# A change to a kernel

A Trainium2 kernel in raw Bass. Each change is traced through the code before it is run; then its result is given, and at the end why.

## The inputs

From the reference program:

~~~python
D_MODEL = 1024
BATCH = 1
SEQ = 1024
DEPTH = 1
CHUNK = 64
S5_WIDTH = 512
S5_GROUP = 16
S5_GROUPS = S5_WIDTH // S5_GROUP
S5_STATE = 64
CONV_WIDTH = 512
CONV_K = 3
ATTN_HEADS = 8
HEAD_DIM = 64
ATTN_WIDTH = ATTN_HEADS * HEAD_DIM
Q_BLOCK = 128
N_BRANCH = 3
MIX_WIDTH = S5_WIDTH + CONV_WIDTH + ATTN_WIDTH
D_FF = 4 * D_MODEL
IN_WIDTH = S5_WIDTH + 3 * CONV_WIDTH + 3 * ATTN_WIDTH + ATTN_HEADS + N_BRANCH * D_MODEL
EPS = 1e-6
NEG_INF = -1e30
ATTN_HEADS_PER_GROUP = 8
DILATED_GROUPS = ((128, 1), (512, 4), (2048, 16))
N_DIL = len(DILATED_GROUPS)
ATTN_WIDTH_2 = ATTN_HEADS_PER_GROUP * HEAD_DIM
ROPE_DIM = HEAD_DIM // 4
ROPE_THETA = 500000.0
BLK = 128
SGU_CHUNK = 128
SGU_GROUPS = 8
SGU_WIDTH = D_MODEL // 2
SGU_GROUP_DIM = SGU_WIDTH // SGU_GROUPS
D_FF_2 = -(-8 * D_MODEL // (3 * 256)) * 256
QKV_COLS = 3 * N_DIL * ATTN_WIDTH_2
IN_COLS = QKV_COLS + 2 * SGU_WIDTH + 2 * D_MODEL
_drawn_inputs = setup_inputs
def setup_inputs(seed=0):
    out = dict(first_inputs(seed))
    for name, value in second_inputs(seed + 1).items():
        if name != "x":
            out[name + "_2"] = value
    return out
def setup_inputs(seed=0):
    import zlib
    import numpy as np
    out = dict(_drawn_inputs(seed))
    spreads = {}
    factors = {'b_gate': 8.0,
     's5_a_re': 64.0,
     's5_a_im': 112.008,
     's5_log_dt': 111.328,
     's5_b_re': 200.0,
     's5_b_im': 200.0,
     's5_c_re': 200.0,
     's5_c_im': 200.0,
     'norm1_g_2': 8.0,
     'sgu_ln_g_2': 61.824,
     'sgu_ln_b_2': 57.939,
     'b_spatial_2': 2.683,
     'norm2_g_2': 25.042,
     'final_g_2': 23.98}
    for name, (base, spread) in spreads.items():
        noise = np.random.default_rng([zlib.crc32(name.encode()), seed]).standard_normal(out[name].shape)
        drawn = base * np.exp(spread * noise) if base else spread * noise
        out[name] = __import__('jax').numpy.asarray(drawn.astype(out[name].dtype))
    for name, factor in factors.items():
        out[name] = (out[name] * factor).astype(out[name].dtype)
    return out
~~~

## The kernel

This version passes the check below. Parts that the changes do not touch are left out, as marked.

~~~python
from contextlib import ExitStack
import concourse.bass as bass
from concourse import mybir
F32 = mybir.dt.float32
F32R = mybir.dt.float32r
I32 = mybir.dt.int32
ALU = mybir.AluOpType
ACT = mybir.ActivationFunctionType
AX = mybir.AxisListType.X
P = 128
L = 1024
D = 1024
KT = D // P
HALF = 512
EPS = 1e-6
# ... lines 16 to 19 left out
DFF = 4 * D
O_U, O_X, O_B, O_C = 0, 512, 1024, 1536
O_Q, O_K, O_V, O_F, O_G = 2048, 2560, 3072, 3584, 3592
DFF2 = 2816
NDIL = 3
O2_QKV, O2_U, O2_V, O2_GA, O2_GB = 0, 4608, 5120, 5632, 6656
SC, NC = 8, 128
GB = 8
V_NORM = 0
V_BG = 7 * KT
# ... lines 30 to 46 left out
    def __init__(self, sem):
        self.sem, self.n = sem, 0
    def take(self, n):
        base = self.n
        self.n += n
        return base
def hybrid_kernel(nc, A, out, upto=99):
    ctx = ExitStack()
    with ctx:
        def sb(name, shape, dt=F32, at=ctx):
            return at.enter_context(nc.sbuf_tensor(name, shape, dt))
        def sig(name):
            return Signal(ctx.enter_context(nc.semaphore(name)))
        ps = ctx.enter_context(nc.psum_tensor("ps", [P, 8, HALF], F32))
        scratch = {n: nc.dram_tensor(n, s, F32).ap() for n, s in (
            ("x_keep", [P, KT, L]), ("y_keep", [3, P, 4, L]), ("dil_keep", [NDIL, L, HEADS, HD + 2]))}
# ... lines 63 to 67 left out
        ones = cst[:, 4 * P:5 * P]
# ... lines 69 to 74 left out
        rstd = sb("rstd", [P, L])
        bf = sb("bf", [P, 1])
        raw = [sb(f"raw{j}", [P, UNIT]) for j in range(2)]
# ... lines 78 to 83 stand in the diff
            at = ExitStack()
            made = [sb(n, s, d, at) for n, s, d in items]
            at.close()
            return made
# ... lines 88 to 106 left out
        at_big = ExitStack()
        big = sb("big", [P, KT, L], F32, at_big)
# ... lines 109 to 117 stand in the diff
        at_big.close()
        (COSR, SINR, Q2, K2, V2, rt, rp, PB2, PT2, OS, mx2) = phase([
# ... lines 120 to 134 left out
        s_hi, s_lo, s_begun = sig("unit_hi_ready"), sig("unit_lo_ready"), sig("unit_begun")
        pe_a, pe_b = sig("pe_tile_a"), sig("pe_tile_b")
        dve_a, dve_b, act_a, act_b = sig("dve_took_a"), sig("dve_took_b"), sig("act_took_a"), sig("act_took_b")
        dv, ac, po, pe_s = sig("dve_step"), sig("act_step"), sig("pool_step"), sig("pe_step")
        d_in, d_in2 = sig("loaded"), sig("loaded_more")
        d_out, d_out_pool = sig("stored"), sig("stored_by_gpsimd")
        d_const, d_vec = sig("constants_loaded"), sig("vectors_loaded")
        def unit_no(c, i=None, per=2):
            return c, i, per
        def upto_unit(u, off):
            c, i, per = u
            return c + off if i is None else per * i + (c + off)
        def load_unit(sp, u, src, shape):
            c, i, per = u
            if c >= 2:
# ... lines 150 to 158 stand in the diff
            if c >= 2:
                act.wait_ge(s_begun.sem, upto_unit(u, 0))
            nc.scalar.activation(whi[c % 2][:, :], raw[c % 2][:, :], ACT.Copy).then_inc(s_hi.sem, 1)
        def split_lo(pool, u):
            c, i, per = u
            if c >= N_UNITS and i is None:
                return
            pool.wait_ge(s_hi.sem, upto_unit(u, 1))
            nc.gpsimd.tensor_tensor(wlo[c % 2][:, :], raw[c % 2][:, :], whi[c % 2][:, :].bitcast(F32),
                                    ALU.subtract).then_inc(s_lo.sem, 1)
# ... lines 169 to 176 left out
        def unit_view(c, ks):
            cols = 1024 if ks == 4 else UNIT
            hi_lo = [w[c % 2][:, 0:cols].rearrange("p (k n) -> p k n", k=ks) for w in (whi, wlo)]
            return lambda a, k, lo, n: hi_lo[a][:, k, lo:lo + n]
        def feature_tiles(pe, u, ks, src, bank, waits, ready):
            w = unit_view(u[0], ks)
            pe.wait_ge(s_lo.sem, upto_unit(u, 1))
            for n in range(4):
                m, half = n // 2, n % 2
                for s, v in waits(n):
# ... lines 187 to 192 stand in the diff
            def __init__(self):
# ... lines 194 to 208 stand in the diff
            return b
        class LoadX(Stage):
            def __init__(self):
                super().__init__()
                self.a, self.da = pe_a.take(16), dve_a.take(16)
                self.i = (d_in.take(64), d_in2.take(64))
            def act(self, e):
                for t in range(8):
                    if t >= 2:
                        e.wait_ge(pe_a.sem, self.a + 2 * (t - 1))
                    e.dma_start(sq[:, t % 2, :], A["x"][0, t * P:(t + 1) * P, :]).then_inc((d_in, d_in2)[t % 2].sem, 16)
# ... lines 220 to 232 left out
            def dve(self, e):
                for n in range(16):
                    t, q = n // 2, n % 2
                    e.wait_ge(pe_a.sem, self.a + n + 1)
                    nc.vector.tensor_copy(big[:, 4 * q:4 * q + 4, t * P:(t + 1) * P],
                                          ps[:, n % 4, :].rearrange("p (k t) -> p k t", k=4)).then_inc(dve_a.sem, 1)
        class Vectors(Stage):
            def __init__(self):
                super().__init__()
                self.p, self.d = pe_s.take(1), dv.take(1)
            def pe(self, e):
                self.begin(e)
                e.wait_ge(d_vec.sem, 16 * 10)
                nc.tensor.transpose(ps[:, 4, 0:V_N], ht[0:V_N, 0, 0:P], ident[0:V_N, 0:V_N]).then_inc(pe_s.sem, 1)
            def dve(self, e):
# ... lines 248 to 348 stand in the diff
                d_out.take(16)
            def act(self, e):
# ... lines 351 to 369 stand in the diff
                                                   in1=rstd[:, :], op0=ALU.mult, op1=ALU.mult).then_inc(dv.sem, 1)
                for n in range(16):
                    e.wait_ge(pe_a.sem, self.a + n + 1)
# ... lines 373 to 379 stand in the diff
                    t, q = n // 2, n % 2
                    if n >= 4:
                        e.wait_ge(dve_a.sem, self.da + n - 3)
                    for j in range(4):
                        last = nc.tensor.transpose(ps[:, n % 4, j * P:(j + 1) * P],
# ... lines 385 to 429 stand in the diff
            def __init__(self, w_in, gate_col, w_branch, bias):
                super().__init__()
                self.w_in, self.gate_col, self.wb, self.bias = w_in, gate_col, w_branch, bias
                nb = self.nb = len(w_branch)
                self.u = take_units(8 * nb)
                self.a, self.b = pe_a.take(16 * nb), pe_b.take(16 * nb)
# ... lines 436 to 443 stand in the diff
                return 8 * i + (self.d[b] + (n - 3 if b == 1 else 2 * n - 6))
            def sp(self, e):
# ... lines 446 to 450 left out
            def act(self, e):
                self.begin(e)
                for b in range(self.nb):
# ... lines 454 to 465 stand in the diff
                            nc.scalar.activation(bcur[:, :], vecs[:, bass.ds(2 * i + (self.bias + 8 * b), 2)],
                                                 ACT.Copy).then_inc(ac.sem, 1)
                        split_hi(e, unit_no(self.u + 8 * b + 1, i))
                        for n in range(4):
                            if n == 0 and self.bias is not None:
                                e.wait_ge(ac.sem, i + (self.ac + self.per * b + 5))
# ... lines 472 to 475 left out
                            else:
                                nc.scalar.activation(
                                    gate[:, n, :], ps[:, n, :], ACT.Sigmoid,
# ... lines 479 to 496 stand in the diff
                            e.wait_ge(act_a.sem, 4 * i + (self.aa + 16 * b + n + 1))
                            e.wait_ge(pe_b.sem, 4 * i + (self.b + 16 * b + n + 1))
# ... lines 499 to 501 left out
                            else:
                                nc.vector.tensor_tensor(gate[:, n, :], gate[:, n, :], ps[:, 4 + n, :],
                                                        ALU.mult).then_inc(dv.sem, 1)
# ... lines 505 to 521 stand in the diff
                self.u = take_units(n * (self.g + 1))
# ... lines 523 to 528 stand in the diff
                return [unit_no(first + j, i, per) for j in range(self.g + 1)]
            def slots(self, e, ups, down):
# ... lines 531 to 533 left out
                with e.Fori(0, pairs) as i:
                    for c in range(2):
                        us = self.units_of(c, i)
                        ups(c + 1, i, us[:-1])
                        down(c, i, us[-1])
                for c in range(2 * pairs, n):
                    us = self.units_of(c, None)
# ... lines 541 to 546 left out
            def at(base, step, c, i):
                return base + step * c if i is None else 2 * step * i + (base + step * c)
            def sp(self, e):
                def col(c, i):
                    return 256 * c if i is None else e.snap(512 * i + 256 * c)
                def ups(c, i, us):
                    for w, u in zip(self.ups, us):
                        load_unit(e, u, w[:, bass.ds(col(c, i), 256)].rearrange("(k p) n -> p k n", p=P), (KT, 256))
# ... lines 555 to 560 stand in the diff
                    split_hi(e, (us[0][0] + 1,) + us[0][1:])
                    for n in range(4):
                        if not (i is None and c == 0):
                            e.wait_ge(dv.sem, self.at(self.d, 8, c - 1, i) + (2 * n + 1))
                        e.wait_ge(pe_a.sem, self.at(self.a, 4 * self.g, c, i) + (n + 1))
                        nc.scalar.activation(fr[:, n, :], ps[:, n, :], ACT.Relu if self.g == 1 else ACT.Silu
                                             ).then_inc(act_a.sem, 1)
                    if self.g == 2:
                        split_hi(e, (us[1][0] + 1,) + us[1][1:])
                def down(c, i, u):
# ... lines 571 to 580 stand in the diff
                        e.wait_ge(dv.sem, self.at(self.d, 8, c, i) + (2 * n + 2))
                        nc.gpsimd.tensor_tensor(f_lo[:, c % 2, n // 2, (n % 2) * HALF:(n % 2 + 1) * HALF],
                                                fv[:, n % 2, :],
                                                f_hi[:, c % 2, n // 2, (n % 2) * HALF:(n % 2 + 1) * HALF].bitcast(F32),
                                                ALU.subtract).then_inc(po.sem, 1)
                def down(c, i, u):
                    split_lo(e, (u[0] + 1,) + u[1:])
                self.slots(e, ups, down)
            def dve(self, e):
                self.begin(e)
                def ups(c, i, us):
# ... lines 592 to 604 left out
                def down(c, i, u):
                    for t in range(16):
                        m, half = t // 2, t % 2
                        e.wait_ge(pe_b.sem, self.at(self.b, 16, c, i) + (t + 1))
                        e.wait_ge(dve_b.sem, self.at(self.db, 16, c, i) + (t - 15))
                        dst = big[:, m, half * HALF:(half + 1) * HALF]
# ... lines 611 to 624 stand in the diff
                    w = unit_view(u[0], 2)
                    e.wait_ge(s_lo.sem, upto_unit(u, 1))
                    e.wait_ge(po.sem, self.at(self.o, 4, c, i) + 5)
                    for t in range(16):
                        m, half = t // 2, t % 2
                        e.wait_ge(dve_b.sem, self.at(self.db, 16, c, i) + (t - 3))
# ... lines 631 to 642 left out
            def __init__(self):
                super().__init__()
                self.u = take_units(2)
                self.a, self.aa = pe_a.take(16), act_a.take(16)
                self.out = d_out.take(64)
# ... lines 648 to 722 left out
                    e.dma_start(scratch["y_keep"][0, :, f, :], YA[:, :]).then_inc(d_out.sem, 16)
# ... lines 724 to 966 left out
            def __init__(self):
                super().__init__()
                self.u = take_units(6)
                self.a, self.aa = pe_a.take(24), act_a.take(8)
                self.d = dv.take(1 + 2 * 14)
                self.out = d_out.take(16)
# ... lines 973 to 989 left out
                e.dma_start(scratch["y_keep"][1], cacc[:, :, :]).then_inc(d_out.sem, 16)
            def pool(self, e):
                for k in range(6):
                    split_lo(e, unit_no(self.u + k + 1))
# ... lines 994 to 1019 left out
            def pe(self, e):
                self.begin(e)
                for j in range(2):
                    feature_tiles(e, unit_no(self.u + 3 * j), KT, H, 0,
                                  lambda n: [(dv, self.d + 1 + 14 * (j - 1) + 7 * (n // 2 + 1))] if j else [], pe_a)
                    feature_tiles(e, unit_no(self.u + 3 * j + 1), KT, H, 4, lambda n: [], pe_a)
                    feature_tiles(e, unit_no(self.u + 3 * j + 2), KT, H, 0,
                                  lambda n: [(act_a, self.aa + 4 * j + n + 1)], pe_a)
        class Decay(Stage):
            def __init__(self):
                super().__init__()
                self.u = take_units(1)
                self.a, self.d, self.c = pe_a.take(2), dv.take(6), ac.take(3)
# ... lines 1033 to 1044 left out
            def pool(self, e):
                split_lo(e, unit_no(self.u + 1))
# ... lines 1047 to 1063 left out
            def pe(self, e):
                self.begin(e)
                u = unit_no(self.u)
                w = unit_view(u[0], KT)
                e.wait_ge(s_lo.sem, upto_unit(u, 1))
                for half in range(2):
                    mm3(ps[:, half, :], lambda a, k: w(a, k, 0, P),
                        lambda b, k: H[b][:, k, half * HALF:(half + 1) * HALF], KT, half == 0).then_inc(pe_a.sem, 1)
# ... lines 1072 to 1102 left out
                    e.dma_start(scratch["y_keep"][2], Yc[:, :, :]).then_inc(d_out.sem, 16)
            def pool(self, e):
                for k in range(3):
                    split_lo(e, unit_no(self.u + k + 1))
# ... lines 1107 to 1203 left out
        class Rope(Stage):
            def __init__(self):
                super().__init__()
                self.i, self.d, self.c = d_in.take(16), dv.take(10), ac.take(3)
# ... lines 1208 to 1215 left out
            def dve(self, e):
# ... lines 1217 to 1231 left out
                step(nc.vector.tensor_scalar(ang, ang, 3.1415925, -3.1415925, ALU.min, ALU.max))
                e.wait_ge(ac.sem, self.c + 2)
# ... lines 1234 to 1241 stand in the diff
                self.a, self.da = pe_a.take(16 + 8), dve_a.take(16 + 8)
                self.b, self.db = pe_b.take(8), dve_b.take(8)
                self.p, self.d, self.c = pe_s.take(8), dv.take(32 + 8), ac.take(8)
                d_out_pool.take(16 * 8)
            def sp(self, e):
                for k in range(3):
# ... lines 1248 to 1259 stand in the diff
                        last = nc.scalar.activation(
                            PB2[:, b % 2, h, lo:256],
# ... lines 1262 to 1264 left out
            def pool(self, e):
# ... lines 1266 to 1268 left out
                for b in range(8):
                    e.wait_ge(dv.sem, self.d + 32 + b + 1)
# ... lines 1271 to 1277 stand in the diff
                        j, half = n // 2, n % 2
# ... lines 1279 to 1311 left out
                for b in range(8):
# ... lines 1313 to 1324 left out
                    e.wait_ge(pe_s.sem, self.p + b + 1)
# ... lines 1326 to 1333 stand in the diff
                w = unit_view(u[0], KT)
                e.wait_ge(s_lo.sem, upto_unit(u, 1))
# ... lines 1336 to 1382 left out
            def __init__(self):
                super().__init__()
                self.i = (d_in.take(64), d_in2.take(64))
                self.d, self.c = dv.take(8 * 16), ac.take(8)
                self.a, self.da = pe_a.take(8), dve_a.take(8)
                d_out.take(16)
# ... lines 1389 to 1398 left out
                e.dma_start(scratch["y_keep"][0], Yd[:, :, :]).then_inc(d_out.sem, 16)
# ... lines 1400 to 1483 left out
                e.dma_start(scratch["y_keep"][1], gu[:, :, :]).then_inc(d_out.sem, 16)
            def pool(self, e):
                for k in range(4):
                    split_lo(e, unit_no(self.u + k + 1))
# ... lines 1488 to 1547 left out
        w_branch = A["w_branch"][0]
        stages = []
        def add(stage, stores=True):
            if isinstance(stage, S5):
                stage.close()
# ... lines 1553 to 1558 stand in the diff
        add(Norm(V_NORM))
        add(S5())
        add(Conv())
# ... lines 1562 to 1587 stand in the diff
        def _(sp):
            sp.dma_start(cst[:, :], A["constants"]).then_inc(d_const.sem, 16)
            for n, name in enumerate(("g_pre_mix", "g_post_mix", "g_pre_mlp", "g_post_mlp", "norm1_g_2", "norm2_g_2",
                                      "final_g_2")):
                v = A[name].rearrange("(k p) -> k p", p=P) if len(A[name].shape) == 1 else A[name][0].rearrange("(k p) -> k p", p=P)
                sp.dma_start(ht[8 * n:8 * n + 8, 0, 0:P], v).then_inc(d_vec.sem, 16)
# ... lines 1594 to 1655 left out
~~~

## The check

Each version is built for the chip and then run in the instruction-level simulator with its race detector on. The run must end, and the outputs must be finite and agree with the reference within bounds. A version can fail by a data race, a semaphore race, a deadlock, NaN or inf, wrong values, a read of memory that it has not written, or a refusal by the build. The simulator fills memory that was never written with NaN and refuses most reads of bytes that still belong to an earlier tile. The race detector takes semaphore waits and drains, with what follows from them, as order. Queue order serves between TensorE's matmuls and transposes, except in the row-tile case below; on another engine it does not order a compute instruction's write after an earlier compute instruction's read, whatever the distance. It also counts as data races, when nothing orders them, two engines on one PSUM bank and 32-partition quadrant, reads included; two matmuls from different row tiles of one tiling mode into one bank and quadrant; and two Pool instructions in which different Q7 cores both read or both write the same 16 partitions, the cores being counted from each operand's start partition. A wait on an engine's compute instruction covers its earlier compute instructions. Most reads of SBUF or PSUM bytes last written under another tensor's name are refused, padding included.

## Change 1, to the kernel above

~~~diff
--- before.py
+++ after.py
@@ -78,6 +78,8 @@
         whi = [sb(f"whi{j}", [P, UNIT], F32R) for j in range(2)]
         wlo = [sb(f"wlo{j}", [P, UNIT], F32R) for j in range(2)]
         h_hi = sb("h_hi", [P, KT, L], F32R)
+        with ExitStack() as at_low:
+            xh = sb("xh", [P, KT, L], F32, at_low)
         h_lo = sb("h_lo", [P, KT, L], F32R)
         H = (h_hi, h_lo)
         def phase(items):
@@ -109,9 +111,8 @@
         (y_hi, y_lo, yt, gate, bcur) = phase([
             ("y_hi", [P, 4, L], F32R), ("y_lo", [P, 4, L], F32R),
             ("yt", [P, 2, L], F32), ("gate", [P, 4, HALF], F32), ("bcur", [P, 2], F32)])
-        (xr, sq, ssp, ht) = phase([
-            ("xr", [P, KT, L], F32), ("sq", [P, 2, L], F32),
-            ("ssp", [P, L], F32), ("ht", [P, 2, L], F32)])
+        (xr, sq, ht) = phase([
+            ("xr", [P, KT, L], F32), ("sq", [P, 3, L], F32), ("ht", [P, 2, L], F32)])
         (f_hi, f_lo, fr, fv) = phase([
             ("f_hi", [P, 2, 2, L], F32R), ("f_lo", [P, 2, 2, L], F32R),
             ("fr", [P, 4, HALF], F32), ("fv", [P, 2, HALF], F32)])
@@ -150,9 +151,9 @@
                 sp.wait_ge(s_lo.sem, upto_unit(u, -1))
             k, n = shape
             sp.dma_start(raw[c % 2][:, 0:k * n].rearrange("p (k n) -> p k n", k=k), src).then_inc(ld[c % 2].sem, 16)
-        def split_hi(act, u):
+        def split_hi(act, u, early=False):
             c, i, per = u
-            if c >= N_UNITS and i is None:
+            if i is None and (c >= N_UNITS or (c in early_units and not early)):
                 return
             half = 16 * (c // 2 + 1)
             act.wait_ge(ld[c % 2].sem, half if i is None else 8 * per * i + half)
@@ -187,6 +188,24 @@
                     pe.wait_ge(s.sem, v)
                 mm3(ps[:, bank + n, :], lambda a, k: w(a, k, m * P, P),
                     lambda b, k: src[b][:, k, half * HALF:(half + 1) * HALF], ks, n == 0).then_inc(ready.sem, 1)
+        def first_tiles(pe, u, src, waits, ready, kwait):
+            w = unit_view(u[0], KT)
+            pe.wait_ge(s_lo.sem, upto_unit(u, 1))
+            for n in range(4):
+                for s, v in waits(n):
+                    pe.wait_ge(s.sem, v)
+            for k in range(KT):
+                kwait(k)
+                for n in range(4):
+                    m, half = n // 2, n % 2
+                    for q, (a, b) in enumerate(((0, 0), (0, 1), (1, 0))):
+                        last = nc.tensor.matmul(ps[:, n, :], w(a, k, m * P, P),
+                                                src[b][:, k, half * HALF:(half + 1) * HALF],
+                                                start=(k == 0 and q == 0), stop=(k == KT - 1 and q == 2))
+                        if k == 0 and n == 0 and q == 0:
+                            last.then_inc(s_begun.sem, 1)
+                    if k == KT - 1:
+                        last.then_inc(ready.sem, 1)
         compute_signals = [pe_a, pe_b, dve_a, dve_b, act_a, act_b, dv, ac, po, pe_s, d_in, d_in2]
         marks = [{}, {}]
         class Stage:
@@ -194,15 +213,16 @@
                 self.after = [(x, n) for x, n in marks[-1].items() if n and marks[-2].get(x, 0) != n]
             def close(self, stores=True):
                 marks.append({x: x.n for x in compute_signals + ([d_out, d_out_pool] if stores else [])})
-            def begin(self, e):
+            def begin(self, e, stores=True):
                 for x, n in self.after:
-                    e.wait_ge(x.sem, n)
+                    if stores or x not in (d_out, d_out_pool):
+                        e.wait_ge(x.sem, n)
             def sp(self, e): pass
             def act(self, e): pass
             def pool(self, e): pass
             def dve(self, e): pass
             def pe(self, e): pass
-        units = [0]
+        units, early_units = [0], []
         def take_units(n):
             b = units[0]
             units[0] += n
@@ -248,101 +268,104 @@
                 e.wait_ge(pe_s.sem, self.p + 1)
                 nc.vector.tensor_copy(vecs[:, :], ps[:, 4, 0:V_N]).then_inc(dv.sem, 1)
         class Rstd:
-            def __init__(self):
-                self.a, self.d, self.p = ac.take(9), dv.take(10), pe_s.take(1)
-            def act(self, e):
+            def __init__(self, bank):
+                self.bank = bank
+                self.a, self.d, self.p = ac.take(9), dv.take(2), pe_s.take(8)
+            def act(self, e, final):
                 for k in range(KT):
-                    if k >= 2:
-                        e.wait_ge(dv.sem, self.d + k - 1)
-                    nc.scalar.activation(sq[:, k % 2, :], big[:, k, :], ACT.Square).then_inc(ac.sem, 1)
-                e.wait_ge(dv.sem, self.d + 9)
+                    for x, n in final(k):
+                        e.wait_ge(x.sem, n)
+                    if k >= 3:
+                        e.wait_ge(pe_s.sem, self.p + k - 2)
+                    nc.scalar.activation(sq[:, k % 3, :], big[:, k, :], ACT.Square).then_inc(ac.sem, 1)
+                e.wait_ge(dv.sem, self.d + 1)
                 nc.scalar.activation(rstd[:, :], rstd[:, :], ACT.Sqrt).then_inc(ac.sem, 1)
             def dve(self, e):
+                e.wait_ge(pe_s.sem, self.p + 8)
+                nc.vector.tensor_scalar(rstd[:, :], ps[:, self.bank:self.bank + 2, :].rearrange("p a n -> p (a n)"),
+                                        1.0 / D, EPS, ALU.mult, ALU.add).then_inc(dv.sem, 1)
+                e.wait_ge(ac.sem, self.a + 9)
+                nc.vector.reciprocal(rstd[:, :], rstd[:, :]).then_inc(dv.sem, 1)
+                e.wait_ge(dv.sem, self.d + 2)
+            def pe(self, e):
                 for k in range(KT):
                     e.wait_ge(ac.sem, self.a + k + 1)
-                    if k == 0:
-                        nc.vector.tensor_copy(ssp[:, :], sq[:, 0, :]).then_inc(dv.sem, 1)
-                    else:
-                        e.wait_ge(dv.sem, self.d + k)
-                        nc.vector.tensor_tensor(ssp[:, :], ssp[:, :], sq[:, k % 2, :], ALU.add).then_inc(dv.sem, 1)
-                e.wait_ge(pe_s.sem, self.p + 1)
-                nc.vector.tensor_scalar(rstd[:, :], ps[:, 4:6, :].rearrange("p a n -> p (a n)"), 1.0 / D, EPS,
-                                        ALU.mult, ALU.add).then_inc(dv.sem, 1)
-                e.wait_ge(ac.sem, self.a + 9)
-                nc.vector.reciprocal(rstd[:, :], rstd[:, :]).then_inc(dv.sem, 1)
-                e.wait_ge(dv.sem, self.d + 10)
-            def pe(self, e):
-                e.wait_ge(dv.sem, self.d + 8)
-                for half in range(2):
-                    last = nc.tensor.matmul(ps[:, 4 + half, :], ones, ssp[:, half * HALF:(half + 1) * HALF],
-                                            start=True, stop=True)
-                last.then_inc(pe_s.sem, 1)
+                    for half in range(2):
+                        last = nc.tensor.matmul(ps[:, self.bank + half, :], ones,
+                                                sq[:, k % 3, half * HALF:(half + 1) * HALF],
+                                                start=k == 0, stop=k == KT - 1)
+                    last.then_inc(pe_s.sem, 1)
         def vec(row, k):
             return vecs[:, row + k:row + k + 1]
+        def after_a(k):
+            return max(2 * k, 1)
+        def after_b(k):
+            return min(2 * k + 3, 2 * KT)
+        def in_pairs(a, b):
+            for k in range(KT):
+                a(k)
+                if k:
+                    b(k - 1)
+            b(KT - 1)
         class Norm(Stage):
-            def __init__(self, row):
+            def __init__(self, row, post=None, x=None, x_in=None, final=None, bank=4, keep=False):
                 super().__init__()
-                self.row, self.r = row, Rstd()
-                self.a, self.d, self.o = ac.take(8), dv.take(8), po.take(8)
+                self.row, self.post, self.x, self.x_in, self.final, self.keep = row, post, x, x_in, final, keep
+                if post is not None:
+                    self.r0, self.d0 = Rstd(bank), dv.take(16)
+                self.r = Rstd(4)
+                self.a, self.d = ac.take(8), dv.take(16)
+                early_units.append(units[0] + 1)
+                self.next_unit = units[0]
+                if keep:
+                    d_out.take(16)
+            def ready(self, k):
+                return [(dv, self.d + after_b(k))]
             def act(self, e):
-                self.begin(e)
-                self.r.act(e)
+                if self.final is None:
+                    self.begin(e)
+                final = self.final or (lambda k: [])
+                if self.post is not None:
+                    self.r0.act(e, final)
+                    final = lambda k: [(dv, self.d0 + after_b(k))]
+                self.r.act(e, final)
+                if self.keep:
+                    e.dma_start(scratch["x_keep"], big[:, :, :]).then_inc(d_out.sem, 16)
                 for k in range(KT):
-                    e.wait_ge(dv.sem, self.d + k + 1)
+                    e.wait_ge(dv.sem, self.d + after_a(k))
                     nc.scalar.activation(h_hi[:, k, :], ht[:, k % 2, :], ACT.Copy).then_inc(ac.sem, 1)
+                    if k == 4:
+                        split_hi(e, unit_no(self.next_unit + 1), early=True)
             def dve(self, e):
-                self.begin(e)
+                if self.final is None:
+                    self.begin(e)
+                if self.post is not None:
+                    self.r0.dve(e)
+                    e.wait_ge(d_in.sem, self.x_in + 16)
+                    def scale(k):
+                        nc.vector.scalar_tensor_tensor(out=big[:, k, :], in0=big[:, k, :], scalar=vec(self.post, k),
+                                                       in1=rstd[:, :], op0=ALU.mult, op1=ALU.mult).then_inc(dv.sem, 1)
+                    def add_x(k):
+                        e.wait_ge(dv.sem, self.d0 + after_a(k))
+                        nc.vector.tensor_tensor(big[:, k, :], big[:, k, :], self.x[:, k, :], ALU.add).then_inc(dv.sem, 1)
+                    in_pairs(scale, add_x)
                 self.r.dve(e)
-                for k in range(KT):
+                def normed(k):
                     if k >= 2:
-                        e.wait_ge(po.sem, self.o + k - 1)
+                        e.wait_ge(dv.sem, self.d + after_b(k - 2))
                     nc.vector.scalar_tensor_tensor(out=ht[:, k % 2, :], in0=big[:, k, :], scalar=vec(self.row, k),
                                                    in1=rstd[:, :], op0=ALU.mult, op1=ALU.mult).then_inc(dv.sem, 1)
-            def pool(self, e):
-                self.begin(e)
-                for k in range(KT):
+                def low(k):
                     e.wait_ge(ac.sem, self.a + k + 1)
-                    nc.gpsimd.tensor_tensor(h_lo[:, k, :], ht[:, k % 2, :], h_hi[:, k, :].bitcast(F32),
-                                            ALU.subtract).then_inc(po.sem, 1)
+                    nc.vector.tensor_tensor(h_lo[:, k, :], ht[:, k % 2, :], h_hi[:, k, :].bitcast(F32),
+                                            ALU.subtract).then_inc(dv.sem, 1)
+                in_pairs(normed, low)
             def pe(self, e):
-                self.begin(e)
+                if self.final is None:
+                    self.begin(e)
+                if self.post is not None:
+                    self.r0.pe(e)
                 self.r.pe(e)
-        class Residual(Stage):
-            def __init__(self, row, keep=True):
-                super().__init__()
-                self.row, self.keep = row, keep
-                self.r = Rstd() if row is not None else None
-                self.d = dv.take(8 + (8 if self.r else 0))
-                self.i = d_in.take(16)
-                if keep:
-                    d_out.take(16)
-            def act(self, e):
-                self.begin(e)
-                e.dma_start(xr[:, :, :], scratch["x_keep"]).then_inc(d_in.sem, 16)
-                if self.r:
-                    self.r.act(e)
-                if self.keep:
-                    e.wait_ge(dv.sem, self.d + (16 if self.r else 8))
-                    e.wait_ge(d_in.sem, self.i + 16)
-                    e.dma_start(scratch["x_keep"], big[:, :, :]).then_inc(d_out.sem, 16)
-            def dve(self, e):
-                self.begin(e)
-                n = 0
-                if self.r:
-                    self.r.dve(e)
-                    for k in range(KT):
-                        nc.vector.scalar_tensor_tensor(out=big[:, k, :], in0=big[:, k, :], scalar=vec(self.row, k),
-                                                       in1=rstd[:, :], op0=ALU.mult, op1=ALU.mult).then_inc(dv.sem, 1)
-                    n = KT
-                e.wait_ge(d_in.sem, self.i + 16)
-                for k in range(KT):
-                    if n:
-                        e.wait_ge(dv.sem, self.d + k + 1)
-                    nc.vector.tensor_tensor(big[:, k, :], big[:, k, :], xr[:, k, :], ALU.add).then_inc(dv.sem, 1)
-            def pe(self, e):
-                self.begin(e)
-                if self.r:
-                    self.r.pe(e)
         class Store0(Stage):
             def __init__(self):
                 super().__init__()
@@ -351,19 +374,17 @@
                 self.begin(e)
                 e.dma_start(scratch["x_keep"], big[:, :, :]).then_inc(d_out.sem, 16)
         class Final(Stage):
-            def __init__(self):
+            def __init__(self, final):
                 super().__init__()
-                self.r = Rstd()
+                self.final, self.r = final, Rstd(0)
                 self.d, self.a, self.da = dv.take(8), pe_a.take(16), dve_a.take(16)
                 d_out.take(16 * 8)
             def act(self, e):
-                self.begin(e)
-                self.r.act(e)
+                self.r.act(e, self.final)
                 for t in range(8):
                     e.wait_ge(dve_a.sem, self.da + 2 * t + 2)
                     e.dma_start(out[0, t * P:(t + 1) * P, :], xr[:, t, :]).then_inc(d_out.sem, 16)
             def dve(self, e):
-                self.begin(e)
                 self.r.dve(e)
                 for k in range(KT):
                     nc.vector.scalar_tensor_tensor(out=big[:, k, :], in0=big[:, k, :], scalar=vec(V_NORM + 6 * KT, k),
@@ -373,7 +394,6 @@
                     nc.vector.tensor_copy(xr[:, n // 2, (n % 2) * HALF:(n % 2 + 1) * HALF],
                                           ps[:, n % 4, :]).then_inc(dve_a.sem, 1)
             def pe(self, e):
-                self.begin(e)
                 self.r.pe(e)
                 e.wait_ge(dv.sem, self.d + 8)
                 for n in range(16):
@@ -385,45 +405,53 @@
                                                    big[:, 4 * q + j, t * P:(t + 1) * P], ident)
                     last.then_inc(pe_a.sem, 1)
         class Out(Stage):
-            def __init__(self, w):
+            def __init__(self, w, merge, add_x):
                 super().__init__()
-                self.w = w
+                self.w, self.merge, self.add_x = w, merge, add_x
                 self.u, self.a, self.da = take_units(4), pe_a.take(16), dve_a.take(16)
-                self.ac, self.o = ac.take(8), po.take(8)
+                self.ac, self.d, self.x_in = ac.take(8), dv.take(8), d_in.take(16)
+            def final(self, k):
+                return [(dve_a, self.da + 2 * k + 2)]
             def sp(self, e):
                 for j in range(4):
                     load_unit(e, unit_no(self.u + j), w_cols(self.w, 0, 256 * j, KT, 256), (KT, 256))
             def act(self, e):
-                self.begin(e)
+                e.wait_ge(pe_a.sem, self.a)
                 for k in range(KT):
+                    e.wait_ge(dv.sem, self.merge.final(k))
                     nc.scalar.activation(h_hi[:, k, :], big[:, k, :], ACT.Copy).then_inc(ac.sem, 1)
+                e.wait_ge(pe_b.sem, self.merge.b + 16 * self.merge.nb)
+                e.dma_start(xr[:, :, :], scratch["x_keep"]).then_inc(d_in.sem, 16)
                 with e.Fori(0, 2) as i:
                     for j in range(2):
                         split_hi(e, unit_no(self.u + 1 + j, i))
             def pool(self, e):
-                self.begin(e)
-                for k in range(KT):
-                    e.wait_ge(ac.sem, self.ac + k + 1)
-                    nc.gpsimd.tensor_tensor(h_lo[:, k, :], big[:, k, :], h_hi[:, k, :].bitcast(F32),
-                                            ALU.subtract).then_inc(po.sem, 1)
                 with e.Fori(0, 2) as i:
                     for j in range(2):
                         split_lo(e, unit_no(self.u + 1 + j, i))
             def dve(self, e):
-                self.begin(e)
+                for k in range(KT):
+                    e.wait_ge(ac.sem, self.ac + k + 1)
+                    nc.vector.tensor_tensor(h_lo[:, k, :], big[:, k, :], h_hi[:, k, :].bitcast(F32),
+                                            ALU.subtract).then_inc(dv.sem, 1)
+                e.wait_ge(dv.sem, self.d + 8)
+                if self.add_x:
+                    e.wait_ge(d_in.sem, self.x_in + 16)
                 with e.Fori(0, 2) as i:
                     for n in range(8):
                         e.wait_ge(pe_a.sem, 8 * i + (self.a + n + 1))
-                        k = n // 2
-                        nc.vector.tensor_copy(big[:, bass.ds(4 * i + k, 1), (n % 2) * HALF:(n % 2 + 1) * HALF],
-                                              ps[:, n % 4, :].unsqueeze(1)).then_inc(dve_a.sem, 1)
+                        at = (slice(None), bass.ds(4 * i + n // 2, 1), slice((n % 2) * HALF, (n % 2 + 1) * HALF))
+                        if self.add_x:
+                            nc.vector.tensor_tensor(big[at], ps[:, n % 4, :].unsqueeze(1), xr[at], ALU.add
+                                                    ).then_inc(dve_a.sem, 1)
+                        else:
+                            nc.vector.tensor_copy(big[at], ps[:, n % 4, :].unsqueeze(1)).then_inc(dve_a.sem, 1)
             def pe(self, e):
-                self.begin(e)
-                e.wait_ge(po.sem, self.o + 8)
-                with e.Fori(0, 2) as i:
-                    for j in range(2):
-                        feature_tiles(e, unit_no(self.u + j, i), KT, H, 0,
-                                      lambda n: [(dve_a, 8 * i + (self.da + 4 * j + n - 3))], pe_a)
+                first_tiles(e, unit_no(self.u), H, lambda n: [], pe_a,
+                            lambda k: e.wait_ge(dv.sem, self.d + k + 1))
+                for j in range(1, 4):
+                    feature_tiles(e, unit_no(self.u + j), KT, H, 0,
+                                  lambda n: [(dve_a, self.da + 4 * j + n - 3)], pe_a)
         def w_cols(w, row0, col0, ks, n):
             return w[row0:row0 + ks * P, col0:col0 + n].rearrange("(k p) n -> p k n", p=P)
         class Merge(Stage):
@@ -436,8 +464,10 @@
                 self.aa = act_a.take(16 * nb)
                 self.d = [dv.take(16 if b == 0 else 32) for b in range(nb)]
                 self.per = 4 if bias is None else 8
-                self.ac, self.o = ac.take(self.per * nb), po.take(4 * nb)
+                self.ac, self.lo = ac.take(self.per * nb), dve_a.take(4 * nb)
                 self.i = (d_in.take(32 * nb), d_in2.take(32 * nb))
+            def final(self, k):
+                return self.d[-1] + 4 * (k + 1)
             def taken(self, b, i, n):
                 if b == 0:
                     return 4 * i + (self.d[0] + n - 3)
@@ -454,12 +484,15 @@
                     for k in range(4):
                         n = 4 * b + k
                         if n >= 2:
-                            e.wait_ge(po.sem, self.o + n - 1)
-                        if n >= 4 and k == 0:
+                            e.wait_ge(dve_a.sem, self.lo + n - 1)
+                        e.dma_start(yt[:, k % 2, :], scratch["y_keep"][b, :, k, :]).then_inc((d_in, d_in2)[k % 2].sem, 16)
+                        if k == 0:
+                            continue
+                        if k == 1 and b:
                             e.wait_ge(pe_b.sem, self.b + 16 * b)
-                        e.dma_start(yt[:, k % 2, :], scratch["y_keep"][b, :, k, :]).then_inc((d_in, d_in2)[k % 2].sem, 16)
-                        e.wait_ge((d_in, d_in2)[k % 2].sem, self.i[k % 2] + 16 * (n // 2 + 1))
-                        nc.scalar.activation(y_hi[:, k, :], yt[:, k % 2, :], ACT.Copy).then_inc(ac.sem, 1)
+                        for kk in (0, 1) if k == 1 else (k,):
+                            e.wait_ge((d_in, d_in2)[kk % 2].sem, self.i[kk % 2] + 16 * ((4 * b + kk) // 2 + 1))
+                            nc.scalar.activation(y_hi[:, kk, :], yt[:, kk % 2, :], ACT.Copy).then_inc(ac.sem, 1)
                     with e.Fori(0, 4) as i:
                         if self.bias is not None:
                             e.wait_ge(act_a.sem, 4 * i + (self.aa + 16 * b))
@@ -479,18 +512,17 @@
                                     bias=bcur[:, n // 2:n // 2 + 1]).then_inc(act_a.sem, 1)
                         split_hi(e, unit_no(self.u + 8 * b + 2, i))
             def pool(self, e):
-                self.begin(e)
                 for b in range(self.nb):
-                    for k in range(4):
-                        e.wait_ge(ac.sem, self.ac + self.per * b + k + 1)
-                        nc.gpsimd.tensor_tensor(y_lo[:, k, :], yt[:, k % 2, :], y_hi[:, k, :].bitcast(F32),
-                                                ALU.subtract).then_inc(po.sem, 1)
                     with e.Fori(0, 4) as i:
                         split_lo(e, unit_no(self.u + 8 * b + 1, i))
                         split_lo(e, unit_no(self.u + 8 * b + 2, i))
             def dve(self, e):
                 self.begin(e)
                 for b in range(self.nb):
+                    for k in range(4):
+                        e.wait_ge(ac.sem, self.ac + self.per * b + k + 1)
+                        nc.vector.tensor_tensor(y_lo[:, k, :], yt[:, k % 2, :], y_hi[:, k, :].bitcast(F32),
+                                                ALU.subtract).then_inc(dve_a.sem, 1)
                     with e.Fori(0, 4) as i:
                         for n in range(4):
                             dst = big[:, bass.ds(2 * i + n // 2, 1), (n % 2) * HALF:(n % 2 + 1) * HALF]
@@ -505,17 +537,19 @@
                                 e.wait_ge(dv.sem, 8 * i + (self.d[b] + 2 * n + 1))
                                 nc.vector.tensor_tensor(dst, dst, gate[:, n, :].unsqueeze(1), ALU.add).then_inc(dv.sem, 1)
             def pe(self, e):
-                self.begin(e)
+                self.begin(e, stores=False)
                 for b in range(self.nb):
-                    e.wait_ge(po.sem, self.o + 4 * b + 4)
                     with e.Fori(0, 4) as i:
                         feature_tiles(e, unit_no(self.u + 8 * b, i), KT, H, 0,
                                       lambda n: [(act_a, 4 * i + (self.aa + 16 * b + n - 3))], pe_a)
+                        e.wait_ge(dve_a.sem, self.lo + 4 * b + 4)
                         feature_tiles(e, unit_no(self.u + 8 * b + 1, i), 4, (y_hi, y_lo), 4,
                                       lambda n: [(dv, self.taken(b, i, n))], pe_b)
         class FeedForward(Stage):
-            def __init__(self, ups, down, width):
+            def __init__(self, ups, down, width, norm, onto_x, load_x=False):
                 super().__init__()
+                self.norm, self.onto_x, self.stored = norm, onto_x, d_out.n
+                self.x_in = d_in.take(16) if load_x else None
                 self.ups, self.down, self.n = ups, down, width // 256
                 self.g = len(ups)
                 n = self.n
@@ -523,6 +557,8 @@
                 self.a, self.b = pe_a.take(4 * self.g * n), pe_b.take(16 * n)
                 self.aa, self.db, self.d = act_a.take(4 * n), dve_b.take(16 * n), dv.take(8 * n)
                 self.o = po.take(4 * n + 1)
+            def final(self, k):
+                return [(po, self.o + 4 * self.n + 1), (dve_b, self.db + 16 * (self.n - 1) + 2 * k + 2)]
             def units_of(self, c, i):
                 per = 2 * (self.g + 1)
                 first = self.u + self.g + (self.g + 1) * c
@@ -555,6 +591,10 @@
                 def down(c, i, u):
                     load_unit(e, u, self.down[bass.ds(col(c, i), 256), :].rearrange("(k p) n -> p k n", p=P), (2, D))
                 self.slots(e, ups, down)
+                if self.x_in is not None:
+                    e.wait_ge(d_out.sem, self.stored)
+                    e.wait_ge(pe_a.sem, self.a + 4 * self.g * self.n)
+                    e.dma_start(xh[:, :, :], scratch["x_keep"]).then_inc(d_in.sem, 16)
             def act(self, e):
                 self.begin(e)
                 def ups(c, i, us):
@@ -571,10 +611,16 @@
                     split_hi(e, (u[0] + 1,) + u[1:])
                 self.slots(e, ups, down)
             def pool(self, e):
-                self.begin(e)
-                nc.gpsimd.memset(big[:, :, :], 0.0).then_inc(po.sem, 1)
+                split_lo(e, unit_no(self.u + 1))
+                self.begin(e)
+                if self.onto_x:
+                    nc.gpsimd.memset(fv[:, 0, 0:1], 0.0).then_inc(po.sem, 1)
+                else:
+                    e.wait_ge(d_out.sem, self.stored)
+                    nc.gpsimd.memset(big[:, :, :], 0.0).then_inc(po.sem, 1)
                 def ups(c, i, us):
-                    split_lo(e, (us[0][0] + 1,) + us[0][1:])
+                    if not (c == 0 and i is None):
+                        split_lo(e, (us[0][0] + 1,) + us[0][1:])
                     if self.g == 2:
                         split_lo(e, (us[1][0] + 1,) + us[1][1:])
                     for n in range(4):
@@ -611,14 +657,17 @@
                         nc.vector.tensor_tensor(dst, dst, ps[:, 4 + t % 4, :], ALU.add).then_inc(dve_b.sem, 1)
                 self.slots(e, ups, down)
             def pe(self, e):
-                self.begin(e)
                 def ups(c, i, us):
                     first = i is None and c == 0
-                    if self.g == 1:
+                    if first:
+                        first_tiles(e, us[0], H, lambda n: [], pe_a,
+                                    lambda k: [e.wait_ge(x.sem, n) for x, n in self.norm.ready(k)])
+                    elif self.g == 1:
                         feature_tiles(e, us[0], KT, H, 0, lambda n: [(act_a, self.at(self.aa, 4, c, i) + (n - 3))], pe_a)
                     else:
                         feature_tiles(e, us[0], KT, H, 0,
-                                      lambda n: [] if first else [(dv, self.at(self.d, 8, c, i) + (2 * n - 7))], pe_a)
+                                      lambda n: [(dv, self.at(self.d, 8, c, i) + (2 * n - 7))], pe_a)
+                    if self.g == 2:
                         feature_tiles(e, us[1], KT, H, 0,
                                       lambda n: [(act_a, self.at(self.aa, 4, c, i) + (n + 1))], pe_a)
                 def down(c, i, u):
@@ -1234,8 +1283,9 @@
                 step(nc.vector.tensor_scalar(ang2, ang2, -1.0, 1.5707963267948966, ALU.mult, ALU.add))
                 step(nc.vector.tensor_scalar(SINR[:, :], SINR[:, :], c_rsgn, None, ALU.mult))
         class Dilated(Stage):
-            def __init__(self, g, hg):
+            def __init__(self, g, hg, norm=None):
                 super().__init__()
+                self.norm, self.stored = norm, d_out_pool.n
                 self.g, self.hg, self.dil = g, hg, (1, 4, 8)[g]
                 self.prev = [(b > 0, b % 2 == 1, False)[g] for b in range(8)]
                 self.u = take_units(3)
@@ -1248,12 +1298,14 @@
                     c = O2_QKV + 1536 * k + 512 * self.g + 256 * self.hg
                     load_unit(e, unit_no(self.u + k), w_cols(A["w_in_2"][0], 0, c, KT, 256), (KT, 256))
             def act(self, e):
-                self.begin(e)
+                self.begin(e, stores=False)
                 for k in range(3):
                     split_hi(e, unit_no(self.u + k + 1))
                 for b in range(8):
                     lo = 0 if self.prev[b] else P
                     e.wait_ge(dve_a.sem, self.da + 16 + b + 1)
+                    if b == 0 and self.stored:
+                        e.wait_ge(d_out_pool.sem, self.stored)
                     if b >= 2:
                         e.wait_ge(pe_b.sem, self.b + b - 1)
                     for h in range(4):
@@ -1271,7 +1323,7 @@
                     s, st = ((b * P, 1), (b // 2 + 4 * P * (b % 2), 4), (b, 8))[self.g]
                     e.dma_start(dst[s:s + st * (P - 1) + 1:st], OS[:, b, :, :]).then_inc(d_out_pool.sem, 16)
             def dve(self, e):
-                self.begin(e)
+                self.begin(e, stores=False)
                 dil = self.dil
                 for k, X in enumerate((Q2, K2)):
                     for n in range(4):
@@ -1326,8 +1378,12 @@
                     nc.vector.tensor_copy(OS[:, b, :, 0:HD], ps[:, 6 + b % 2, 0:256].rearrange("p (h n) -> p h n", h=4)
                                           ).then_inc(dv.sem, 1)
             def pe(self, e):
-                self.begin(e)
-                for k in range(2):
+                if self.norm is None:
+                    self.begin(e, stores=False)
+                else:
+                    first_tiles(e, unit_no(self.u), H, lambda n: [], pe_a,
+                                lambda k: [e.wait_ge(x.sem, n) for x, n in self.norm.ready(k)])
+                for k in range(0 if self.norm is None else 1, 2):
                     feature_tiles(e, unit_no(self.u + k), KT, H, 0,
                                   lambda n: [(dve_a, self.da + 4 * (k - 1) + n + 1)] if k else [], pe_a)
                 u = unit_no(self.u + 2)
@@ -1553,6 +1609,7 @@
             else:
                 stage.close(stores)
             stages.append(stage)
+            return stage
         add(LoadX())
         add(Vectors())
         add(Store0(), False)
@@ -1562,26 +1619,23 @@
         add(Decay())
         for hg in range(2):
             add(Attention(hg))
-        add(Merge(A["w_in"][0], [O_G + D * b for b in range(3)], [w_branch[512 * b:512 * b + 512] for b in range(3)], V_BG))
-        add(Out(A["w_out"][0]))
-        add(Residual(V_NORM + KT), False)
-        add(Norm(V_NORM + 2 * KT))
-        add(FeedForward([A["w_ff1"][0]], A["w_ff2"][0], DFF))
-        add(Residual(V_NORM + 3 * KT), False)
-        add(Norm(V_NORM + 4 * KT))
+        merge = add(Merge(A["w_in"][0], [O_G + D * b for b in range(3)],
+                          [w_branch[512 * b:512 * b + 512] for b in range(3)], V_BG))
+        mixed = add(Out(A["w_out"][0], merge, add_x=False))
+        norm = add(Norm(V_NORM + 2 * KT, post=V_NORM + KT, x=xr, x_in=mixed.x_in, final=mixed.final, keep=True), False)
+        ff = add(FeedForward([A["w_ff1"][0]], A["w_ff2"][0], DFF, norm, onto_x=False, load_x=True))
+        norm = add(Norm(V_NORM + 4 * KT, post=V_NORM + 3 * KT, x=xh, x_in=ff.x_in, final=ff.final, bank=0, keep=True))
         add(Rope())
         for g in range(NDIL):
             for hg in range(2):
-                add(Dilated(g, hg))
+                add(Dilated(g, hg, norm if g + hg == 0 else None))
         add(Combine())
         add(Spatial())
-        add(Merge(A["w_in_2"][0], [O2_GA, O2_GB], [A["w_proj_attn_2"][0], A["w_proj_sgu_2"][0]], None))
-        add(Out(A["w_out_2"][0]))
-        add(Residual(None), False)
-        add(Norm(V_NORM + 5 * KT))
-        add(FeedForward([A["w_ffn_gate_2"][0], A["w_ffn_up_2"][0]], A["w_ffn_down_2"][0], DFF2))
-        add(Residual(None, keep=False))
-        add(Final())
+        merge = add(Merge(A["w_in_2"][0], [O2_GA, O2_GB], [A["w_proj_attn_2"][0], A["w_proj_sgu_2"][0]], None))
+        mixed = add(Out(A["w_out_2"][0], merge, add_x=True))
+        norm = add(Norm(V_NORM + 5 * KT, final=mixed.final))
+        ff = add(FeedForward([A["w_ffn_gate_2"][0], A["w_ffn_up_2"][0]], A["w_ffn_down_2"][0], DFF2, norm, onto_x=True))
+        add(Final(ff.final))
         N_UNITS = units[0]
         block = ctx.enter_context(nc.Block())
         @block.sync
~~~

### Trace

1. Hunks in order.
- `xh` (8·1024·4 = 32 KiB) is allocated, freed, and `h_lo` takes its bytes.
- The phase `(xr, sq, ht)`: `sq` grows to 3 slots, `ssp` goes.
- `split_hi` gains `early`, with `early_units`.
- `first_tiles` is new: banks 0..3, `s_begun`, `ready`.
- `begin` gains `stores`.
- `Rstd`: `ones` matmuls accumulate per k; `dv` 2, `ac` 9, `pe_s` 8; bank 0 or 4.
- `Norm` absorbs `Residual`; the low half moves from Pool to DVE.
- `Final`, `Out`, `Merge`: low halves on DVE, several `begin`s dropped.
- `FeedForward`: `xh` load, `onto_x` with a memset of `fv[:, 0, 0:1]`, early `split_lo`.
- `Dilated`: weaker begins, `first_tiles`, `stored`.
- The stage list is rewired.

2. Layout after `big`: `xr` 0..32 KiB, `sq` 32..44, `ht` 44..52; `y_hi`/`y_lo` 0..32, `yt` 32..40, `gate` 40..48; `f_hi`/`f_lo` 0..32, `fr` 32..40, `fv` 40..44. The old phase was 32+8+4+8 = 52 KiB and the new one is 32+12+8 = 52, so space is unchanged.

3. Is `xh` safe over `h_lo`? SP waits `pe_a.sem, self.a + 4 * self.g * self.n`, so all `ups` reads of `h_lo` have ended. `self.stored` is `d_out.n` after Norm took its 16, so `x_keep` is complete. `add_x` reads `xh` under its own name after `d_in`. `low` rewrites `h_lo` only after the second `Rstd`, whose squares waited for `d0 + after_b(7)` = d0+16. The bytes are ordered both ways.

4. Pair counts: the order is a0, a1, b0, a2, b1 ... a7, b6, b7. a0 gives 1, a1 2, b0 3, a4 8, b4 11, a7 14, b7 16. `max(2k,1)` and `min(2k+3,16)` match. `normed(2)` waits for 3; `low(0)` had waited for the ScalarE read of `ht[0]`. Slot reuse is closed.

5. `Rstd`: square k=3 writes `sq` slot 0 and waits `pe_s` p+1, the matmul of k=0; k=7 waits p+5, the matmul of k=4, the same slot 1. Each half has its own bank, with start at k=0 and stop at k=7. After a feed-forward, bank 0 or 1 could still have a reader: `final` waits `po` o+4n+1, which follows every `fr`/`fv` step, so banks 0..3 are drained while downs use 4..7. The second `Rstd` on 4 and 5 waits for `add_x(0)`, after all down additions on DVE.

6. `Merge`: b=1, k=0 has n=4 and waits `lo+3`, the third low half, which frees `yt` slot 0 (n=2). k=1 waits `lo+4`, and `pe_b` before `y_hi` is rewritten. `d_in` for kk=0 is 16·(4//2+1)=48, the third load. `final(k)` = d+4(k+1): 8 increments per trip make two k rows, so k=7 gives 32. These agree.

7. `Out`: ScalarE waits `pe_a.sem, self.a` before rewriting `h_hi`. The `xr` load waits for all `pe_b`, so `y_hi`/`y_lo` are free. DVE waits d+8 before overwriting `big`. Unit j=1 waits da+n+1, correct for banks 0..3. `add_x` has one PSUM input, which DVE allows. Norm's first square waits da+2, behind all DVE uses of `yt` and `gate`.

8. Can the early split deadlock? At k=4 ScalarE needs `s_begun` ≥ u+1, so PE must start unit u. In the feed-forwards and the first `Dilated`, `first_tiles` starts after d+3, which k=0 already permits. Before `S5` no units are taken in the printed constructors, so c=1 skips the `c >= 2` wait. Later static splits of that unit return through `early_units`. The S5 calls are left out.

9. SP waits for all `ups` before loading the next stage's unit. The last down unit was loaded before that wait, and PE's last `ups` needs nothing later. No cycle appears.

10. Stores: Pool waits `d_out` before `memset(big)`. The mark of the Norm before `Rope` includes `d_out`, different from the feed-forward's mark, so `Rope` waits if it begins with stores (its begin lines are left out). In `Dilated`, `self.stored` is waited for before b=0's exponentials; where the two extra `OS` columns are written is left out.

11. The new access `nc.gpsimd.memset(fv[:, 0, 0:1], 0.0)` runs in the second feed-forward. Earlier readers of those bytes (`sq` slot 2) are covered by Pool's `begin`. What orders it against DVE's first write of `fv[:, 0, :]`? That write needs `act_a` for `fr[0]` and `pe_a` for units u and u+1. PE needs `s_lo` for u and u+1. `split_lo(unit u+1)` now stands before the memset, so that increment says nothing of the memset; the next Pool split, u+2, comes after it but is not needed for chunk 0, n=0. DVE's own `begin` covers Norm only.

12. Could a `po` wait on DVE close it? The memset is o+1; `f_lo` n of chunk c is o+4c+n+2. Reusing `fv[n % 2]` needs the read of n-2, thus o+4c+n. For c=0, n=0 that is o, already met without the memset; only a stricter wait would cover it. The DVE lines are left out, so the value is not settled. PE's `at(self.o, 4, c, i) + 5` guards only the downs. In the old code the memset touched `big`, whose first DVE write came behind that wait; the new target is written earlier. Engines are independent streams with only semaphores between them, as the Trainium skill's architecture page states.

13. `Final`: `xr` writes over `f_hi`/`f_lo` follow `pe_a` transposes, after all downs. The residual is already in `big`, so the values agree.

14. Weighing: counts, layout, banks and the early split close. The one access for which no printed line gives an order is the one-column memset of `fv` against DVE's first `fv` write; an exact slot wait would leave it open. The forecast leans to a data race there, with real doubt because the DVE wait is unseen.

Verdict before the run: it fails with a data race (chance of passing: 50 in 100).

### Result

The version failed with a data race.

~~~text
RaceCondition: Single-core race (core 0)
WRITE(fv) without proper synchronization with prior op WRITE(fv) which is Pool instruction #271, but this WRITE is only synchronized with Pool instructions through #270.
Prior Instruction I-2774 :  PL Memset wait:S[pe_step]>=161 out=[dt.float32@fv_set:[[1024, 128], [1, 1]]] mode=Const constant=0  update:S[pool_step]++1
Current Instruction I-7501 : DVE TensorTensor wait:S[pe_tile_a]>=529 out=[dt.float32@fv_set:[[1024, 128], [1, 512]]] in=[dt.float32@fr_set:[[2048, 128], [1, 512]], dt.float32@ps_set:[[4096, 128], [1, 512]]] op=AluOpType.mult  update:S[dve_step]++1
~~~

## Trying a fix

Step 11 found it: I-2774, Pool #271, is the `fv` memset; I-7501 is DVE's first `fv` product, whose `pe_tile_a>=529` reaches only the preceding split, #270. With `onto_x`, the memset must precede `split_lo`, whose `s_lo` increment PE needs before DVE's product.

~~~diff
--- before.py
+++ after.py
@@ -612,8 +612,10 @@
                 self.slots(e, ups, down)
             def pool(self, e):
-                split_lo(e, unit_no(self.u + 1))
+                if not self.onto_x:
+                    split_lo(e, unit_no(self.u + 1))
                 self.begin(e)
                 if self.onto_x:
                     nc.gpsimd.memset(fv[:, 0, 0:1], 0.0).then_inc(po.sem, 1)
+                    split_lo(e, unit_no(self.u + 1))
                 else:
                     e.wait_ge(d_out.sem, self.stored)
~~~

The second matmul group waits for `s_lo` at u+2, now raised after the memset, so its `pe_a` carries the order to DVE. All counts and the layout stay. No cycle appears: Norm needs PE to begin only unit u, whose low half an earlier stage split, so Pool's `begin` can finish. The first feed-forward keeps its order. What remains is a later fault in the downs or in `Final`, hidden so far. Chance of passing: 84 in 100.

The patched version passed the check.

The run confirms that the order now reaches DVE's first `fv` write and that no second fault was hidden; the patched version was not run on a chip. The patch cures the fault. In the second feed-forward it gives up the early `split_lo` of unit u+1, which now waits for Norm. "the memset must precede `split_lo`" is too strong: a DVE wait for `pool_step` at o+1 would order it too.

## Why change 1 failed

A wait on a compute instruction's completion covers the engine's compute instructions before the one that increments, and none after it; this follows from the check's rules, that waits give order and that a wait on an engine's compute instruction covers its earlier compute instructions. Before the change, Pool ran its memset ahead of the split of unit u+1, and the memset's target was `big`, whose first DVE write came later still.

On a chip the engines are ordered only by semaphores, as the Trainium skill's architecture page says, so the order is missing there too. A late memset would put 0 in column 0 of a product; with PE's matmuls in between this is improbable in time. Not run.

The trace in hindsight. The forecast was right. Step 11 decided it: the moved `split_lo` "says nothing of the memset". Recount for step 12: subtraction n of chunk c is o+4c+n+2, so read n-2 is o+4c+n, and chunk 0, n=0 would need only o; consistent. The result settles the doubt about the unseen DVE wait: nothing there covers the memset. Step 10 rested on left-out lines of `Rope` and `Dilated`, step 8 on the left-out S5 calls; the patched version, which keeps them, clears those for the simulator.

To carry over. When an instruction whose increment used to cover another one is moved in front of it, or the other one gets a new target, check that the next access to its bytes from another engine is still ordered after it, by its own wait or through a chain of waits. This holds also for a dummy instruction that is kept only to hold a semaphore count.
